# A change to a kernel

A Trainium2 kernel in raw Bass. Each change is traced through the code before it is run; then its result is given, and at the end why.

## The inputs

From the reference program:

~~~python
D_MODEL = 1024
BATCH = 1
SEQ = 2048
DEPTH = 1
MIX_WIDTH = D_MODEL
RET_WIDTH = MIX_WIDTH // 2
CONV_WIDTH = MIX_WIDTH - RET_WIDTH
RET_HEADS = 4
RET_HEAD_DIM = RET_WIDTH // RET_HEADS
CHUNK = 128
CONV_KERNEL = 31
MEM_LEN = 256
XATTN_HEADS = 4
XATTN_HEAD_DIM = D_MODEL // XATTN_HEADS
D_FF = 4 * D_MODEL
ROPE_THETA = 10000.0
EPS = 1e-6
IN_COLS = 4 * RET_WIDTH + 2 * CONV_WIDTH
kernel_name = "hybrid_retention_conformer_xattn_block"
_drawn_inputs = setup_inputs
def setup_inputs(seed: int = 0) -> dict:
    key = jax.random.key(seed)
    ks = jax.random.split(key, 24)
    f32 = jnp.float32
    def nrm(k, shape, scale):
        return jax.random.normal(k, shape, f32) * scale
    def gain(k, shape):
        return 1.0 + 0.05 * jax.random.normal(k, shape, f32)
    g0 = 1.0 - 2.0 ** (-5.0 - np.arange(RET_HEADS, dtype=np.float32))
    base_logit = jnp.asarray(np.log(g0) - np.log1p(-g0), f32)
    return {
        "x": jax.random.normal(ks[0], (BATCH, SEQ, D_MODEL), f32),
        "mem": jax.random.normal(ks[1], (BATCH, MEM_LEN, D_MODEL), f32),
        "positions": jnp.broadcast_to(jnp.arange(SEQ, dtype=jnp.int32), (BATCH, SEQ)),
        "mix_norm_w": gain(ks[2], (DEPTH, D_MODEL)),
        "w_in": nrm(ks[3], (DEPTH, D_MODEL, IN_COLS), D_MODEL ** -0.5),
        "ret_decay_f": base_logit[None] + 0.1 * jax.random.normal(ks[4], (DEPTH, RET_HEADS), f32),
        "ret_decay_b": base_logit[None] + 0.1 * jax.random.normal(ks[5], (DEPTH, RET_HEADS), f32),
        "ret_gn_w": gain(ks[6], (DEPTH, RET_WIDTH)),
        "ret_gn_b": nrm(ks[7], (DEPTH, RET_WIDTH), 0.02),
        "conv_w": nrm(ks[8], (DEPTH, CONV_KERNEL, 1, CONV_WIDTH), CONV_KERNEL ** -0.5),
        "conv_b": nrm(ks[9], (DEPTH, CONV_WIDTH), 0.02),
        "conv_ln_w": gain(ks[10], (DEPTH, CONV_WIDTH)),
        "conv_ln_b": nrm(ks[11], (DEPTH, CONV_WIDTH), 0.02),
        "w_out": nrm(ks[12], (DEPTH, MIX_WIDTH, D_MODEL), MIX_WIDTH ** -0.5),
        "xattn_norm_w": gain(ks[13], (DEPTH, D_MODEL)),
        "mem_norm_w": gain(ks[14], (DEPTH, D_MODEL)),
        "w_xq": nrm(ks[15], (DEPTH, D_MODEL, D_MODEL), D_MODEL ** -0.5),
        "w_xkv": nrm(ks[16], (DEPTH, D_MODEL, 2 * D_MODEL), D_MODEL ** -0.5),
        "w_xo": nrm(ks[17], (DEPTH, D_MODEL, D_MODEL), D_MODEL ** -0.5),
        "mlp_norm_w": gain(ks[18], (DEPTH, D_MODEL)),
        "w_ff1": nrm(ks[19], (DEPTH, D_MODEL, D_FF), D_MODEL ** -0.5),
        "w_ff2": nrm(ks[20], (DEPTH, D_FF, D_MODEL), D_FF ** -0.5),
        "final_norm_w": gain(ks[21], (D_MODEL,)),
    }
def setup_inputs(seed=0):
    import zlib
    import numpy as np
    out = dict(_drawn_inputs(seed))
    spreads = {}
    factors = {'ret_gn_w': 2.829,
     'ret_gn_b': 7.245,
     'conv_b': 3.812,
     'conv_ln_b': 6.903,
     'xattn_norm_w': 8.0,
     'mem_norm_w': 8.0,
     'mlp_norm_w': 6.601}
    for name, (base, spread) in spreads.items():
        noise = np.random.default_rng([zlib.crc32(name.encode()), seed]).standard_normal(out[name].shape)
        drawn = base * np.exp(spread * noise) if base else spread * noise
        out[name] = __import__('jax').numpy.asarray(drawn.astype(out[name].dtype))
    for name, factor in factors.items():
        out[name] = (out[name] * factor).astype(out[name].dtype)
    return out
~~~

## The kernel

This version passes the check below. Parts that the changes do not touch are left out, as marked.

~~~python
from contextlib import ExitStack
import numpy as np
import concourse.bass as bass
from concourse import mybir
F32 = mybir.dt.float32
F32R = mybir.dt.float32r
I32 = mybir.dt.int32
ALU = mybir.AluOpType
ACT = mybir.ActivationFunctionType
AX = mybir.AxisListType
P = 128
ROPE_THETA = 10000.0
EPS = 1e-6
MAGIC = 1.5 * 2.0 ** 23
TWO_PI_PARTS = (6.28125, 0.0019340515136718750, 1.2556440196931362e-06)
def build(nc, x, mem, positions, mix_norm_w, w_in, ret_decay_f, ret_decay_b, ret_gn_w, ret_gn_b,
          conv_w, conv_b, conv_ln_w, conv_ln_b, w_out, xattn_norm_w, mem_norm_w,
          w_xq, w_xkv, w_xo, mlp_norm_w, w_ff1, w_ff2, final_norm_w, rope_freq, out):
    S, D = x.shape[1], x.shape[2]
    M = mem.shape[1]
    KT = D // P
    NC = 512
    NS = S // NC
    HALF = S // 2
    NH = HALF // NC
    R = ret_gn_w.shape[1]
    CW = conv_b.shape[1]
    CT = CW // P
    TAPS = conv_w.shape[1]
    PAD = TAPS // 2
    HEADS = ret_decay_f.shape[1]
    HD = R // HEADS
    CH = S // P
    XH = 4
    XHD = D // XH
    FF = w_ff1.shape[2]
    FG = FF // D
    KSCALE = float(HD) ** -0.5
    XSCALE = float(XHD) ** -0.5
    assert HD == P and CT == HEADS == XH == NS == 4 and KT == 8 and NH == 2 and M == 2 * P and TAPS == 31
    G_MEM = NS * KT
    G_PROJ = G_MEM + KT
    PROJ = [("a", 16, 4), ("V", 0, 1), ("b", 20, 4), ("V", 1, 1), ("q", 0, 4), ("K", 0, 1),
            ("k", 4, 4), ("K", 1, 1), ("v", 8, 4), ("g", 12, 4)]
    GP = sum(b[2] for b in PROJ)
    BP = len(PROJ)
    CUM = [sum(b[2] for b in PROJ[:i]) for i in range(BP + 1)]
    G_HALF0 = G_PROJ + HEADS * GP
    G_XQ = NH * KT
    G_XO = G_XQ + XH * 8
    G_FF = G_XO + NH * KT
    G_PER_HALF = G_FF + FG * 2 * NH * KT
    J_HALF0 = HEADS * BP
    J_XQ, J_XO, J_FF = KT, 2 * KT, 3 * KT
    J_PER_HALF = J_FF + FG * 2 * KT
    N_PER_HALF = KT + FG * KT
    H_XQ, H_XO, H_FF = 16, 32, 48
    H_PER_HALF = H_FF + FG * 16
    Q_PER_HALF = 48
    xT_d = nc.dram_tensor("xT_d", [KT, P, NS, NC], F32).ap()
    proj_d = nc.dram_tensor("proj_d", [16, P, S], F32).ap()
    conv_d = nc.dram_tensor("conv_d", [CT, P, S], F32).ap()
    y_d = nc.dram_tensor("y_d", [KT, P, S], F32).ap()
    k_d = nc.dram_tensor("k_d", [KT, P, 2, M], F32).ap()
    v_d = nc.dram_tensor("v_d", [KT, P, 2, M], F32).ap()
    tab_d = nc.dram_tensor("tab_d", [2, P, S], F32).ap()
    es = ExitStack()
    with es:
        def sem(name):
            return es.enter_context(nc.semaphore(name))
        def alloc(stack, name, shape, dt):
            return stack.enter_context(nc.sbuf_tensor(name, shape, dt))
        ident = alloc(es, "ident", [P, P], F32)
        mean_mat = alloc(es, "mean_mat", [P, P], F32)
        sel = alloc(es, "sel", [P, P], F32)
        vec = alloc(es, "vec", [P, 60], F32)
        taps = alloc(es, "taps", [P, TAPS * CT], F32)
        cols = alloc(es, "cols", [P, 8], F32)
        eps, freq, half_pi, io_c = cols[:, 0:1], cols[:, 1:2], cols[:, 2:3], cols[:, 3:5]
        dec = alloc(es, "dec", [P, 2, HEADS], F32)
        lg = alloc(es, "lg", [P, 6, 2, HEADS], F32)
        zeta = alloc(es, "zeta", [P, 2, HEADS], F32)
        gch = alloc(es, "gch", [P, 2, HEADS], F32)
        junk = alloc(es, "junk", [P, 8], F32)
        mx, nb, sm, ri = (alloc(es, n, [P, 8], F32) for n in ("mx", "nb", "sm", "ri"))
        alloc(es, "to_4096", [P, 40], F32)
        wraw = alloc(es, "wraw", [P, 2, KT, P], F32)
        whi = alloc(es, "whi", [P, 2, KT, P], F32R)
        wlo = alloc(es, "wlo", [P, 2, KT, P], F32R)
        V_MIX, V_MEM, V_XN, V_MLP, V_FIN, V_CB, V_LNW, V_LNB, V_GNW, V_GNB = 0, 8, 16, 24, 32, 40, 44, 48, 52, 56
        ps = es.enter_context(nc.psum_tensor("ps", [P, 8, NC], F32))
        with ExitStack() as s1:
            xhi = alloc(s1, "xhi", [P, KT, NS, NC], F32R)
            xlo = alloc(s1, "xlo", [P, KT, NS, NC], F32R)
            rs = alloc(s1, "rs", [P, NS, NC], F32)
            rsm = alloc(s1, "rsm", [P, M], F32)
            mhi = alloc(s1, "mhi", [P, KT, M], F32R)
            mlo = alloc(s1, "mlo", [P, KT, M], F32R)
            with ExitStack() as s0:
                xt = alloc(s0, "xt", [P, 2, 4, D // 2], F32)
                memt = alloc(s0, "memt", [P, 2, D], F32)
                gap = alloc(s0, "gap", [P, NC + 2 * PAD], F32)
                xf = alloc(s0, "xf", [P, 4, NC], F32)
                sq0 = alloc(s0, "sq0", [P, 2, NC], F32)
                vrow, trow = xf[:, 0, 0:P], xf[:, 1, 0:P]
            kz = alloc(s1, "kz", [P, 4, M], F32)
            khl = alloc(s1, "khl", [P, 4, 2, M], F32R)
            ang = alloc(s1, "ang", [P, NC], F32)
            turns = alloc(s1, "turns", [P, NC], F32)
            pos_i = alloc(s1, "pos_i", [P, NC], I32)
            upad = alloc(s1, "upad", [P, S + 2 * PAD], F32)
            acc = alloc(s1, "acc", [P, S], F32)
            st = alloc(s1, "st", [P, NS, NC], F32)
        with ExitStack() as s2:
            def b2(name, shape=(P, S), dt=F32):
                return alloc(s2, name, list(shape), dt)
            qb_, qsb, vb, gb = (b2(n) for n in ("q_in", "q_sw", "v_in", "g_in"))
            q_rot_b, k_rot_b, q_f, q_b = (b2(n) for n in ("q_rot", "k_rot", "q_f", "q_b"))
            k_tok, v_tok, v_f, v_b = (b2(n, (P, CH, P)) for n in ("k_tok", "v_tok", "v_f", "v_b"))
            sT = b2("sT", (P, CH, P))
            io_t = sT[:, 0:3, :]
            y_b = b2("y_b", (P, NS, NC))
            st_f = b2("st_f", (P, CH, P))
            dmask = b2("dmask", (P, HEADS, P))
            xi_f, xi_b = b2("xi_f", (P, HEADS, P)), b2("xi_b", (P, HEADS, P))
            rec = b2("rec", (P, NC))
            st_b = b2("st_b", (P, CH, P))
            io_s = b2("io_s", (P, 2, P))
            cos_t, sin_t = b2("cos_t"), b2("sin_t")
            kb_, ksb = b2("k_in"), b2("k_sw")
            sg = b2("sg", (P, NS, NC))
            w1 = b2("w1", (P, 2, NC))
            cv = b2("cv", (P, CT, NC))
            cv_w = b2("cv_w", (P, 2, NC))
            cv_r = b2("cv_r", (P, NC))
        with ExitStack() as s3:
            def b3(name, shape, dt=F32, stack=s3):
                return alloc(stack, name, list(shape), dt)
            with ExitStack() as over:
                y_stage = b3("y_stage", (P, KT, NH, NC), F32, over)
            bhi, ahi, alo = (b3(n, (P, KT, NH, NC), F32R) for n in ("bhi", "ahi", "alo"))
            with ExitStack() as over:
                zfin = b3("zfin", (P, KT, NH, NC), F32, over)
            blo = b3("blo", (P, KT, NH, NC), F32R)
            res = b3("res", (P, KT, NH, NC))
            kh = b3("kh", (P, 2, 2, M), F32R)
            vh = b3("vh", (P, 2, 2, 2, P), F32R)
            with ExitStack() as over:
                rows = b3("rows", (P, 2, D), F32, over)
            pth, ptl = b3("pth", (P, 2, NC), F32R), b3("ptl", (P, 2, NC), F32R)
            rstd = b3("rstd", (P, NH, NC))
            sq = b3("sq", (P, 2, NC))
            ssq = b3("ssq", (P, NH, NC))
            z = b3("z", (P, 2, NC))
            pr = sq[:, :, :].rearrange("p u (t m) -> p u t m", t=2)
            Y_ORDER = [4, 5, 6, 7, 0, 1, 2, 3]
        phase = sem("phase")
        passed = sem("passed")
        consts = sem("consts")
        vec_in, vec_mm, vec_ok = sem("vec_in"), sem("vec_mm"), sem("vec_ok")
        w_full = [sem("w_full0"), sem("w_full1")]
        w_scaled = sem("w_scaled")
        w_hi = sem("w_hi")
        w_ready = sem("w_ready")
        mm_done = sem("mm_done")
        bank_free = sem("bank_free")
        x_in = [sem("x_in0"), sem("x_in1")]
        mem_in = sem("mem_in")
        hi0, sq0_done, ssq_done = sem("hi0"), sem("sq0_done"), sem("ssq_done")
        xf_done = sem("xf_done")
        xf_st = [sem(f"xf_st{n}") for n in range(4)]
        stat_mm, stat_sq, stat_rc = sem("stat_mm"), sem("stat_sq"), sem("stat_rc")
        sig_done, u_done, pad_ok = sem("sig_done"), sem("u_done"), sem("pad_ok")
        conv_step, acc_st = sem("conv_step"), sem("acc_st")
        st_st = [sem(f"st_st{n}") for n in range(NS)]
        kv_hi, kv_lo, vt_mm0 = sem("kv_hi"), sem("kv_lo"), sem("vt_mm0")
        kv_st = [sem(f"kv_st{n}") for n in range(4)]
        G0 = 4
        def released(eng, g):
            eng.wait_ge(bank_free, g + 1 + G0)
        def wait_alone(eng, which, value):
            eng.wait_ge(which, value)
            eng.sem_inc(passed, 1)
        def leave_phase(eng):
            eng.drain().then_inc(phase, 1)
        def end_phase(eng, n):
            leave_phase(eng)
            eng.wait_ge(phase, 5 * n)
        def start_at_one(eng, *semaphores):
            for which in semaphores:
                eng.sem_inc(which, 1)
        block = es.enter_context(nc.Block())
        l_q, l_qs, l_k, l_ks, l_v, l_g = (sem(n) for n in ("l_q", "l_qs", "l_k", "l_ks", "l_v", "l_g"))
        tab_in, tab, tab_sin, tab_st = (sem(n) for n in ("tab_in", "tab", "tab_sin", "tab_st"))
        dec_in, iot, dec_dve, dec_act = (sem(n) for n in ("dec_in", "iot", "dec_dve", "dec_act"))
        l_tab, dpos, dlin, zero_st = sem("l_tab"), sem("dpos"), sem("dlin"), sem("zero_st")
        p_qs, p_ks, p_qf = sem("p_qs"), sem("p_ks"), sem("p_qf")
        r_q, r_k, q_rot, k_rot = sem("r_q"), sem("r_k"), sem("q_rotd"), sem("k_rotd")
        kt_mm, vt_mm, kt_ev, vt_ev = sem("kt_mm"), sem("vt_mm"), sem("kt_ev"), sem("vt_ev")
        v2 = sem("v2")
        kvf_mm, kvb_mm, f_scan, b_scan = sem("kvf_mm"), sem("kvb_mm"), sem("f_scan"), sem("b_scan")
        s_mm, s_ev, y_mm, y_ev = sem("s_mm"), sem("s_ev"), sem("y_mm"), sem("y_ev")
        me_mm, cen, sqd, va_mm, std = sem("me_mm"), sem("cen"), sem("sqd"), sem("va_mm"), sem("std")
        rc, bc_mm, y_mul, y_aff, y_out = (sem(n) for n in ("rc", "bc_mm", "y_mul", "y_aff", "y_out"))
        sgd, gate, y_st = sem("sgd"), sem("gate"), sem("y_st")
        c_in, c_me, c_cen, c_sq, c_va, c_std, c_rc, c_mul, c_gat, c_sig, c_out, c_st = (
            sem(n) for n in ("c_in", "c_me", "c_cen", "c_sq", "c_va", "c_std", "c_rc", "c_mul", "c_gat", "c_sig", "c_out", "c_st"))
        y_in = [sem(f"y_in{k}") for k in range(KT)]
        r_in = [sem(f"r_in{k}") for k in range(KT)]
        ysp_hi, ysp_lo = sem("ysp_hi"), sem("ysp_lo")
        hi_done, lo_done, z_up = sem("hi_done"), sem("lo_done"), sem("z_up")
        sq_done, ss_zero, ss_done = sem("sq_done"), sem("ss_zero"), sem("ss_done")
        n_mm, n_sq, n_rc = sem("n_mm"), sem("n_sq"), sem("n_rc")
        kv_in = sem("kv_in")
        sc_mm, mx_done, nb_done, p_exp, ri_done, p_nrm = (sem(n) for n in ("sc_mm", "mx_done", "nb_done", "p_exp", "ri_done", "p_nrm"))
        pt_mm, pt_hi, pt_lo, o_hi = (sem(n) for n in ("pt_mm", "pt_hi", "pt_lo", "o_hi"))
        zf, f_tr, f_cp = sem("zf"), sem("f_tr"), sem("f_cp")
        f_st = [sem("f_st0"), sem("f_st1")]
        @block.sync
        def _(sp):
            start_at_one(sp, *xf_st)
            def load_weights(j, slot, src):
                sp.wait_ge(w_ready, j + 1)
                sp.dma_start(wraw[:, slot, :, :], src.rearrange("(k p) m -> p k m", p=P)).then_inc(w_full[slot], 16)
            xr = x.rearrange("b (n s p) d -> n p (b s) d", s=4, p=P)
            for s in range(2):
                sp.dma_start(xt[:, s, :, :], xr[0, :, :, s * (D // 2):(s + 1) * (D // 2)]).then_inc(x_in[s], 16)
            sp.wait_ge(x_in[0], 16)
            sp.dma_start(memt[:, :, :], mem.rearrange("b (s p) d -> p (b s) d", p=P)).then_inc(mem_in, 16)
            sp.dma_start(freq[:, :], rope_freq).then_inc(tab_in, 16)
            sp.dma_start(dec[:, 0, :], ret_decay_f[0:1, :].to_broadcast([P, HEADS])).then_inc(dec_in, 16)
            sp.dma_start(dec[:, 1, :], ret_decay_b[0:1, :].to_broadcast([P, HEADS])).then_inc(dec_in, 16)
            def proj_weights(c, b):
                kind, col, _ = PROJ[b]
                if kind == "K":
                    src = w_xkv[0, :, bass.ds((2 * c + col) * P, P)]
                elif kind == "V":
                    src = w_xkv[0, :, bass.ds((KT + 2 * c + col) * P, P)]
                else:
                    src = w_in[0, :, bass.ds((c + col) * P, P)]
                load_weights(BP * c + b, b % 2, src)
            proj_weights(0, 0)
            proj_weights(0, 1)
            with sp.Fori(0, NS) as n:
                for k in range(KT):
                    sp.wait_ge(xf_done, KT * n + k + 1)
                    sp.dma_start(xT_d[k, :, n, :], xf[:, k % 4, :]).then_inc(xf_st[k % 4], 16)
            for b in range(2, BP):
                proj_weights(0, b)
            with sp.Fori(1, HEADS) as c:
                for b in range(BP):
                    proj_weights(c, b)
            for s in range(4):
                sp.wait_ge(xf_st[s], 1 + 16 * NS * KT // 4)
            H2 = P // 2
            def load_k(h):
                sp.dma_start(kb_[:, :], proj_d[4 + h]).then_inc(l_k, 16)
                sp.dma_start(ksb[0:H2, :], proj_d[4 + h, H2:P]).then_inc(l_ks, 16)
                sp.dma_start(ksb[H2:P, :], proj_d[4 + h, 0:H2]).then_inc(l_ks, 16)
            def load_v(h):
                sp.dma_start(vb[:, :], proj_d[8 + h]).then_inc(l_v, 16)
            def load_q(h):
                sp.dma_start(qb_[:, :], proj_d[h]).then_inc(l_q, 16)
                sp.dma_start(qsb[0:H2, :], proj_d[h, H2:P]).then_inc(l_qs, 16)
                sp.dma_start(qsb[H2:P, :], proj_d[h, 0:H2]).then_inc(l_qs, 16)
            def load_g(h):
                sp.dma_start(gb[:, :], proj_d[12 + h]).then_inc(l_g, 16)
            def load_conv(n):
                sp.dma_start(cv[:, :, :], conv_chunk(conv_d, n)).then_inc(c_in, 16)
            def conv_chunk(d, n):
                return d[:, :, n * NC:(n + 1) * NC].rearrange("c p n -> p c n")
            sp.wait_ge(mm_done, G_PROJ + GP * (HEADS - 1) + CUM[8])
            sp.wait_ge(tab_st, 1 + 32 * HEADS)
            sp.dma_start(sin_t[:, :], tab_d[0]).then_inc(l_tab, 16)
            sp.dma_start(cos_t[:, :], tab_d[1]).then_inc(l_tab, 16)
            for n in range(4):
                sp.wait_ge(kv_st[n], 1 + 16 * HEADS)
            for n in range(NS):
                sp.wait_ge(st_st[n], 1 + 16 * 4)
            load_k(0)
            sp.wait_ge(mm_done, G_HALF0)
            load_v(0)
            load_q(0)
            load_g(0)
            for n in range(NS):
                sp.wait_ge(st_st[n], 1 + 16 * 4 * HEADS)
            sp.wait_ge(acc_st, 1 + 16 * HEADS)
            leave_phase(sp)
            sp.wait_ge(phase, 5 * 1)
            load_conv(0)
            for s in range(2):
                load_weights(J_HALF0 + s, s, w_out[0, :, s * P:(s + 1) * P])
            sp.wait_ge(k_rot, 1)
            load_k(1)
            sp.wait_ge(vt_mm, 4)
            load_v(1)
            sp.wait_ge(q_rot, 1)
            load_q(1)
            for h in range(HEADS):
                if h + 1 < HEADS:
                    sp.wait_ge(gate, 4 * (h + 1))
                    load_g(h + 1)
                if h + 2 < HEADS:
                    sp.wait_ge(k_rot, h + 2)
                    load_k(h + 2)
                    sp.wait_ge(vt_mm, 4 * (h + 2))
                    load_v(h + 2)
                    sp.wait_ge(q_rot, h + 2)
                    load_q(h + 2)
                if h + 1 == HEADS:
                    sp.wait_ge(q_rot, HEADS)
                    sp.wait_ge(vt_mm, 4 * HEADS)
                    sp.wait_ge(gate, 4 * HEADS)
                    sp.wait_ge(y_st, 16 * (HEADS - 1))
                    for k in Y_ORDER[:KT - 1]:
                        sp.dma_start(y_stage[:, k, :, :].rearrange("p a b -> p (a b)"), y_d[k, :, 0:HALF]).then_inc(y_in[k], 16)
                sp.wait_ge(y_out, 4 * (h + 1))
                n = NH if h + 1 == HEADS else 0
                sp.dma_start(y_d[h, :, n * NC:S], y_b[:, n:NS, :].rearrange("p a b -> p (a b)")).then_inc(y_st, 16)
                sp.wait_ge(c_out, CT * (h + 1))
                sp.dma_start(conv_chunk(y_d[HEADS:HEADS + CT], h), cv[:, :, :]).then_inc(c_st, 16)
                if h + 1 < HEADS:
                    sp.wait_ge(c_st, 16 * (h + 1))
                    load_conv(h + 1)
            sp.wait_ge(y_st, 16 * HEADS)
            sp.wait_ge(c_st, 16 * HEADS)
            leave_phase(sp)
            for h in range(2):
                J = J_HALF0 + J_PER_HALF * h
                with sp.Fori(1 - h, KT // 2) as i:
                    for s in range(2):
                        load_weights(J + 2 * i + s, s, w_out[0, :, bass.ds((2 * i + s) * P, P)])
                with sp.Fori(0, KT // 2) as i:
                    for s in range(2):
                        load_weights(J + J_XQ + 2 * i + s, s, w_xq[0, :, bass.ds((2 * i + s) * P, P)])
                with sp.Fori(0, KT // 2) as i:
                    for s in range(2):
                        load_weights(J + J_XO + 2 * i + s, s, w_xo[0, :, bass.ds((2 * i + s) * P, P)])
                with sp.Fori(0, FG) as g:
                    with sp.Fori(0, KT // 2) as i:
                        for s in range(2):
# ... lines 342 to 348 left out
        def _(pool):
# ... lines 350 to 375 left out
            def proj_split(c, b):
                first = isinstance(c, int) and b < 2
                used = G_PROJ + GP * c + (CUM[b - 1] if b >= 2 else CUM[BP - 1 + b] - GP)
                split_weights(BP * c + b, 16 * (5 * c + b // 2) + 16, b % 2, None if first else used,
                              V_MEM if PROJ[b][0] in "KV" else V_MIX, BP * c + b)
# ... lines 381 to 394 left out
            def swapped_k(h):
                pool.wait_ge(l_ks, 32 * h + 32)
                pool.tensor_tensor(ksb[:, :], ksb[:, :], sin_t[:, :], ALU.mult).then_inc(p_ks, 1)
            def swapped_q(h):
                pool.wait_ge(l_qs, 32 * h + 32)
                pool.tensor_tensor(qsb[:, :], qsb[:, :], sin_t[:, :], ALU.mult).then_inc(p_qs, 1)
            def decayed_q(h):
                pool.wait_ge(q_rot, h + 1)
                if not isinstance(h, int) or h:
                    pool.wait_ge(y_mm, 4 * h)
                for dst, xi in ((q_f, xi_f), (q_b, xi_b)):
                    pool.tensor_tensor(dst[:, :].rearrange("p (c q) -> p c q", q=P),
                                       q_rot_b[:, :].rearrange("p (c q) -> p c q", q=P),
                                       xi[:, bass.ds(h, 1), :].to_broadcast([P, CH, P]), ALU.mult).then_inc(p_qf, 1)
            def silu(h):
                for i in range(4):
                    pool.wait_ge(sgd, 4 * h + i + 1)
                    pool.tensor_tensor(sg[:, i, :], gb[:, i * NC:(i + 1) * NC], sg[:, i, :], ALU.mult).then_inc(gate, 1)
            def gated(h):
                for i in range(4):
                    pool.wait_ge(gate, 4 * h + i + 1)
                    pool.wait_ge(y_aff, 4 * h + i + 1)
                    dst = y_stage[:, HEADS - 1, i, :] if isinstance(h, int) and h == HEADS - 1 and i < NH else y_b[:, i, :]
                    pool.tensor_tensor(dst, y_b[:, i, :], sg[:, i, :], ALU.mult).then_inc(y_out, 1)
            def conv_silu(h):
                for c in range(CT):
                    pool.wait_ge(c_sig, CT * h + c + 1)
                    pool.tensor_tensor(cv[:, c, :], cv[:, c, :], (w1 if c < 2 else cv_w)[:, c % 2, :], ALU.mult).then_inc(c_out, 1)
# ... lines 423 to 459 left out
            for h in range(2):
                J = J_HALF0 + J_PER_HALF * h
                G = G_HALF0 + G_PER_HALF * h
                N = J_HALF0 + N_PER_HALF * h
                L = 16 * (J_HALF0 // 2) + 16 * (J_PER_HALF // 2) * h + 16
# ... lines 465 to 486 left out
        def _(pe):
# ... lines 488 to 501 left out
            def bank_ready(g):
                pe.wait_ge(bank_free, g + 1)
# ... lines 504 to 549 left out
            def key_tokens(h):
                pe.wait_ge(k_rot, h + 1)
                for i in range(4):
                    for c in range(4):
                        cc = 4 * i + c
                        last = pe.transpose(ps[:, 4 + i, c * P:(c + 1) * P], k_rot_b[:, cc * P:(cc + 1) * P], ident[:, :])
                    last.then_inc(kt_mm, 1)
            def value_tokens(h):
                pe.wait_ge(l_v, 16 * h + 16)
                for i in range(4):
                    pe.wait_ge(kt_ev, 4 * h + i + 1)
                    for c in range(4):
                        cc = 4 * i + c
                        last = pe.transpose(ps[:, 4 + i, c * P:(c + 1) * P], vb[:, cc * P:(cc + 1) * P], ident[:, :])
                    last.then_inc(vt_mm, 1)
# ... lines 565 to 604 left out
            def norms(h):
                pe.wait_ge(c_in, 16 * h + 16)
                pe.wait_ge(cen, 4 * h + 4)
                for c in range(CT):
                    last = pe.matmul(ps[:, 1, :], mean_mat[:, :], cv[:, c, :], start=(c == 0), stop=(c == CT - 1))
                last.then_inc(c_me, 1)
                for i in range(4):
                    pe.wait_ge(sqd, 4 * h + i + 1)
                    pe.matmul(ps[32 * i:32 * i + 32, 0, :], mean_mat[:, 0:32], w1[:, i % 2, :], start=True, stop=True).then_inc(va_mm, 1)
                for c in range(CT):
                    pe.wait_ge(c_sq, CT * h + c + 1)
                    pe.matmul(ps[:, 2, :], mean_mat[:, :], cv_w[:, c % 2, :], start=(c == 0), stop=(c == CT - 1)).then_inc(c_va, 1)
            def spread(h):
                pe.wait_ge(rc, h + 1)
                for i in range(4):
                    pe.matmul(ps[:, 4 + i, :], sel[32 * i:32 * i + 32, :], rec[32 * i:32 * i + 32, :], start=True, stop=True).then_inc(bc_mm, 1)
# ... lines 621 to 633 left out
            def stats(h, count, first):
                pe.wait_ge(ss_done, 2 + count)
                if first is not None:
                    first()
                for n in range(NH):
                    pe.matmul(ps[:, 4 + n, :], mean_mat[:, :], ssq[:, n, :], start=True, stop=True).then_inc(n_mm, 1)
            for h in range(2):
                G = G_HALF0 + G_PER_HALF * h
                J = J_HALF0 + J_PER_HALF * h
                H = H_PER_HALF * h
                def product(i, g, j, hi, lo, ready, order=range(KT)):
                    for s in range(2):
                        for n in range(NH):
                            bank_ready(g + 4 * i + 2 * s + n)
                            gemm(2 * s + n, s, lambda k: hi[:, k, n, :], lambda k: lo[:, k, n, :], NC,
                                 ready if s == 0 and n == 0 else None, order, j + 2 * i + s if n == 0 else None)
                def mix(i, h=h, ready=None):
                    product(i, G_HALF0 + G_PER_HALF * h, J_HALF0 + J_PER_HALF * h, ahi, alo, ready, Y_ORDER)
                def split_done(k, h=h):
                    pe.wait_ge(ysp_lo, KT * h + Y_ORDER.index(k) + 1)
# ... lines 654 to 658 left out
                with pe.Fori(0, XH) as hh:
                    for r in range(2):
                        for n in range(NH):
                            bank_ready(G + G_XQ + 8 * hh + 2 * r + n)
                            gemm(2 * r + n, r, lambda k: bhi[:, k, n, :], lambda k: blo[:, k, n, :], NC,
                                 (lambda k: pe.wait_ge(lo_done, H + 2 * k + 2)) if r == n == 0 else None,
                                 block=J + J_XQ + 2 * hh + r if n == 0 else None)
                    U = 16 * h + 4 * hh
                    pe.wait_ge(kv_in, 128 * h + 32 * hh + 32)
                    def scores(u):
# ... lines 669 to 671 left out
                        for t in range(2):
                            o = ps[:, 4 + u % 2, t * M:(t + 1) * M]
                            tt = 2 * (u % 2) + t
                            for r in range(2):
                                a, b = (q[:, 6 + r, n, tt * P:(tt + 1) * P] for q in (ahi, alo))
                                pe.matmul(o, a, kh[:, r, 0, :], start=(r == 0), stop=False)
                                pe.matmul(o, a, kh[:, r, 1, :], start=False, stop=False)
                                last = pe.matmul(o, b, kh[:, r, 0, :], start=False, stop=(r == 1))
                        last.then_inc(sc_mm, 1)
                    def turn_probs(u):
                        pe.wait_ge(p_nrm, 2 * U + 2 * u + 2)
                        pe.wait_ge(pt_lo, U + u + 1)
                        for m in range(2):
                            for t in range(2):
                                last = pe.transpose(ps[:, 6 + u % 2, (2 * m + t) * P:(2 * m + t + 1) * P],
                                                    pr[:, u % 2, t, m * P:(m + 1) * P], ident[:, :])
                        last.then_inc(pt_mm, 1)
                    def outputs(n):
                        pe.wait_ge(pt_lo, U + 2 * n + 4)
                        for d in range(2):
                            bank_ready(G + G_XQ + 8 * hh + 4 + 2 * n + d)
                            o = ps[:, 2 * n + d, :]
                            for m in range(2):
                                pe.matmul(o, vh[:, d, 0, m, :], pth[:, m, :], start=(m == 0), stop=False)
                                pe.matmul(o, vh[:, d, 0, m, :], ptl[:, m, :], start=False, stop=False)
                                last = pe.matmul(o, vh[:, d, 1, m, :], pth[:, m, :], start=False, stop=(m == 1))
                            last.then_inc(mm_done, 1)
# ... lines 699 to 709 left out
                with pe.Fori(0, KT // 2) as i:
                    product(i, G + G_XO, J + J_XO, ahi, alo, lambda k: released(pe, G + G_XQ + 8 * (k // 2) + 6 + k % 2))
                stats(h, Q_PER_HALF * h + 32, lambda: pe.wait_ge(p_exp, 32 * h + 32 + 4))
                with pe.Fori(0, FG) as g:
                    with pe.Fori(0, KT // 2) as i:
                        product(i, G + G_FF + 32 * g, J + J_FF + 16 * g, bhi, blo,
                                lambda k: pe.wait_ge(lo_done, H + H_XO + 2 * k + 2))
                    with pe.Fori(0, KT // 2) as i:
                        product(i, G + G_FF + 32 * g + 16, J + J_FF + 16 * g + KT, ahi, alo,
                                lambda k: pe.wait_ge(lo_done, H + H_FF + 16 * g + 2 * k + 2))
                stats(h, Q_PER_HALF * h + 48, lambda: pe.wait_ge(n_sq, 6 * h + 4))
# ... lines 721 to 735 left out
        def _(act):
# ... lines 737 to 773 left out
            with act.Fori(0, HEADS) as c:
                G = G_PROJ + GP * c
                def last_of(b):
                    released(act, G + CUM[b + 1] - 1)
                def store_proj(b, tile):
                    for n in range(NS):
                        released(act, G + CUM[b] + n)
                        act.dma_start(proj_d[tile + c, :, n * NC:(n + 1) * NC], st[:, n, :]).then_inc(st_st[n], 16)
                def high(b, slot):
                    act.wait_ge(kv_st[slot], 1 + 16 * c)
                    if slot < 2:
                        act.wait_ge(vt_mm0, 2 * c + slot + 1)
                        act.activation(khl[:, slot, 0, :], ps[:, 6 + slot, 0:M], ACT.Copy).then_inc(kv_hi, 1)
                    else:
                        last_of(b)
                        act.activation(khl[:, slot, 0, :], kz[:, slot, :], ACT.Copy).then_inc(kv_hi, 1)
                def store_kv(slot, order):
                    act.wait_ge(kv_lo, 1 + 4 * c + order + 1)
                    dst = (v_d if slot < 2 else k_d)[2 * c + slot % 2]
                    act.dma_start(dst, khl[:, slot, :, :].bitcast(F32)).then_inc(kv_st[slot], 16)
# ... lines 794 to 826 left out
            def key_evac(h):
                act.wait_ge(kvb_mm, 4 * h)
                for i in range(4):
                    act.wait_ge(kt_mm, 4 * h + i + 1)
                    act.activation(k_tok[:, 4 * i:4 * i + 4, :].rearrange("p c d -> p (c d)"), ps[:, 4 + i, :], ACT.Copy).then_inc(kt_ev, 1)
            def value_evac(h):
                act.wait_ge(y_mm, 4 * h)
                for i in range(4):
                    act.wait_ge(vt_mm, 4 * h + i + 1)
                    act.activation(v_tok[:, 4 * i:4 * i + 4, :].rearrange("p c d -> p (c d)"), ps[:, 4 + i, :], ACT.Copy).then_inc(vt_ev, 1)
            def weighted_values(h):
                act.wait_ge(vt_ev, 4 * h + 4)
                if not isinstance(h, int) or h:
                    wait_alone(act, kvb_mm, 4 * h)
                act.activation(v_f[:, :, :], v_tok[:, :, :], ACT.Copy, scale=zeta[:, 0, bass.ds(h, 1)]).then_inc(v2, 1)
                act.activation(v_b[:, :, :], v_tok[:, :, :], ACT.Copy, scale=zeta[:, 1, bass.ds(h, 1)]).then_inc(v2, 1)
            def affine(h):
                for i in range(4):
                    wait_alone(act, y_mul, 1 + 4 * h + i + 1)
                    act.activation(y_b[:, i, :], y_b[:, i, :], ACT.Identity, bias=vec[:, bass.ds(V_GNB + h, 1)],
                                   scale=vec[:, bass.ds(V_GNW + h, 1)]).then_inc(y_aff, 1)
            def gates(h):
                act.wait_ge(l_g, 16 * h + 16)
                act.wait_ge(y_out, 4 * h)
                for i in range(4):
                    act.activation(sg[:, i, :], gb[:, i * NC:(i + 1) * NC], ACT.Sigmoid).then_inc(sgd, 1)
                act.wait_ge(y_st, 16 * h)
                for i in range(4):
                    act.wait_ge(y_mm, 4 * h + i + 1)
                    act.activation(y_b[:, i, :], ps[:, 4 + i, :], ACT.Copy).then_inc(y_ev, 1)
# ... lines 857 to 874 left out
            def conv_gates(h):
                for c in range(CT):
                    w, b = vec[:, V_LNW + c:V_LNW + c + 1], vec[:, V_LNB + c:V_LNB + c + 1]
                    act.wait_ge(c_mul, CT * h + c + 1)
                    act.activation((w1 if c < 2 else cv_w)[:, c % 2, :], cv[:, c, :], ACT.Sigmoid, bias=b, scale=w).then_inc(c_gat, 1)
                for c in range(CT):
                    w, b = vec[:, V_LNW + c:V_LNW + c + 1], vec[:, V_LNB + c:V_LNB + c + 1]
                    act.wait_ge(c_gat, CT * h + c + 1)
                    act.activation(cv[:, c, :], cv[:, c, :], ACT.Identity, bias=b, scale=w).then_inc(c_sig, 1)
# ... lines 884 to 911 left out
            def split_high(h, tiles):
                for k in tiles:
                    if k != HEADS - 1:
                        act.wait_ge(y_in[k], 16 * h + 16)
                    elif h == 0:
                        act.wait_ge(y_out, 4 * (HEADS - 1) + NH)
                    else:
                        act.wait_ge(y_in[k], 16)
                    act.activation(ahi[:, k, :, :], y_stage[:, k, :, :], ACT.Copy).then_inc(ysp_hi, 1)
            def load_residual(k, h):
                act.dma_start(res[:, k, :, :], xT_d[k, :, bass.ds(2 * h, 2), :]).then_inc(r_in[k], 16)
# ... lines 923 to 929 left out
            for h in range(2):
                G = G_HALF0 + G_PER_HALF * h
                H = H_PER_HALF * h
                Q = Q_PER_HALF * h
                def residual(i, u, hb, qb):
                    for s in range(2):
                        for n in range(NH):
                            e = 4 * i + 2 * s + n
                            released(act, u + 4 * i + 2 * s + n)
                            act.activation(bhi[:, 2 * i + s, n, :], res[:, 2 * i + s, n, :], ACT.Copy).then_inc(hi_done, 1)
                            wait_alone(act, ss_done, qb + e + 1)
                            act.activation(sq[:, n, :], res[:, 2 * i + s, n, :], ACT.Square).then_inc(sq_done, 1)
                def norm_sqrt(count):
                    for n in range(NH):
                        act.wait_ge(n_mm, 6 * h + count + n + 1)
                        act.activation(rstd[:, n, :], ps[:, 4 + n, :], ACT.Sqrt, bias=eps[:, :], scale=P / D).then_inc(n_sq, 1)
# ... lines 946 to 948 left out
                with act.Fori(0, XH) as hh:
                    U = 16 * h + 4 * hh
# ... lines 951 to 954 left out
                    for r in range(2):
                        for n in range(NH):
                            e = 4 * hh + 2 * r + n
                            released(act, G + G_XQ + 8 * hh + 2 * r + n)
                            act.activation(ahi[:, 6 + r, n, :], z[:, n, :], ACT.Copy).then_inc(hi_done, 1)
                    def o_high(n):
                        for d in range(2):
                            act.wait_ge(mm_done, G + G_XQ + 8 * hh + 4 + 2 * n + d + 1)
                            act.activation(ahi[:, 2 * hh + d, n, :], ps[:, 2 * n + d, :], ACT.Copy).then_inc(o_hi, 1)
                    def exponents(u):
                        act.wait_ge(nb_done, U + u + 1)
                        for t in range(2):
                            c = 2 * u + t
                            act.activation(pr[:, u % 2, t, :], ps[:, 4 + u % 2, t * M:(t + 1) * M], ACT.Exp, bias=nb[:, c:c + 1],
                                           scale=XSCALE, accum_out=sm[:, c:c + 1]).then_inc(p_exp, 1)
                    def probs_high(u):
                        act.wait_ge(pt_mm, U + u + 1)
                        act.activation(pth[:, :, (u % 2) * M:(u % 2 + 1) * M],
                                       ps[:, 6 + u % 2, :].rearrange("p (m k) -> p m k", m=2), ACT.Copy).then_inc(pt_hi, 1)
# ... lines 974 to 989 left out
                def hidden_high(g):
                    with act.Fori(0, KT // 2) as i:
                        for s in range(2):
                            for n in range(NH):
                                e = 4 * i + 2 * s + n
                                act.wait_ge(z_up, 64 * h + 16 * g + e + 1)
                                act.activation(ahi[:, 2 * i + s, n, :], z[:, n, :], ACT.Copy).then_inc(hi_done, 1)
                with act.Fori(0, FG - 1) as g:
                    hidden_high(g)
# ... lines 999 to 1034 left out
        def _(dve):
# ... lines 1036 to 1039 left out
            def step(ins, n):
                ins.then_inc(dec_dve, 1)
                dve.wait_ge(dec_dve, n)
# ... lines 1043 to 1080 left out
            with dve.Fori(0, HEADS) as c:
                G = G_PROJ + GP * c
                def evac(b, n, dst):
                    g = CUM[b] + n
                    dve.wait_ge(mm_done, G + g + 1)
                    dve.tensor_tensor(dst, ps[:, g % 4, :], rs[:, n, :], ALU.mult).then_inc(bank_free, 1)
                def evac_kv(b, slot):
                    g = CUM[b]
                    dve.wait_ge(mm_done, G + g + 1)
                    dve.tensor_tensor(kz[:, slot, :], ps[:, g % 4, 0:M], rsm[:, :], ALU.mult).then_inc(bank_free, 1)
                def low(slot, order):
                    dve.wait_ge(kv_hi, 4 * c + order + 1)
                    src = ps[:, 6 + slot, 0:M] if slot < 2 else kz[:, slot, :]
                    dve.tensor_tensor(khl[:, slot, 1, :], src, khl[:, slot, 0, :], ALU.subtract).then_inc(kv_lo, 1)
# ... lines 1095 to 1111 left out
                def turn(m, ins):
                    ins.then_inc(tab, 1)
                    dve.wait_ge(tab, 9 * c + m + 1)
# ... lines 1115 to 1155 left out
            def decay_masks():
                dve.wait_ge(iot, 5)
                dve.tensor_scalar(io_t[:, 1, :], io_t[:, 0, :], 0.0, None, ALU.max).then_inc(dpos, 1)
                dve.wait_ge(dpos, 1)
                step(dve.tensor_scalar(io_t[:, 2, :], io_t[:, 0, :], 0.0, -1.0, ALU.min, ALU.mult), 10)
                for h in range(HEADS):
                    dve.tensor_scalar(dmask[:, h, :], io_t[:, 1, :], lg[:, 5, 0, h:h + 1], None, ALU.mult).then_inc(dlin, 1)
                    dve.wait_ge(dlin, h + 1)
                    step(dve.scalar_tensor_tensor(out=dmask[:, h, :], in0=io_t[:, 2, :], scalar=lg[:, 5, 1, h:h + 1],
                                                  in1=dmask[:, h, :], op0=ALU.mult, op1=ALU.add), 11 + h)
                dve.wait_ge(dec_act, 2 + 4 * HEADS + 1)
                step(dve.tensor_scalar(zeta[:, :, :], zeta[:, :, :], KSCALE, None, ALU.mult), 11 + HEADS)
            def rotate_k(h):
                dve.wait_ge(l_k, 16 * h + 16)
                dve.tensor_tensor(kb_[:, :], kb_[:, :], cos_t[:, :], ALU.mult).then_inc(r_k, 1)
                dve.wait_ge(r_k, h + 1)
                dve.wait_ge(p_ks, h + 1)
                dve.tensor_tensor(k_rot_b[:, :], kb_[:, :], ksb[:, :], ALU.add).then_inc(k_rot, 1)
            def rotate_q(h):
                dve.wait_ge(l_q, 16 * h + 16)
                dve.tensor_tensor(qb_[:, :], qb_[:, :], cos_t[:, :], ALU.mult).then_inc(r_q, 1)
                dve.wait_ge(r_q, h + 1)
                dve.wait_ge(p_qs, h + 1)
                dve.tensor_tensor(q_rot_b[:, :], qb_[:, :], qsb[:, :], ALU.add).then_inc(q_rot, 1)
# ... lines 1180 to 1196 left out
            def masked_scores(h):
                for i in range(4):
                    dve.wait_ge(s_mm, 4 * h + i + 1)
                    dve.tensor_tensor(sT[:, 4 * i:4 * i + 4, :], ps[:, i, :].rearrange("p (c q) -> p c q", c=4),
                                      dmask[:, h, :].unsqueeze(1).to_broadcast([P, 4, P]), ALU.mult).then_inc(s_ev, 1)
# ... lines 1202 to 1214 left out
            def conv_norm(h):
                dve.wait_ge(c_std, 1 + h + 1)
                dve.reciprocal(cv_r[:, :], cv_r[:, :]).then_inc(c_rc, 1)
                dve.wait_ge(c_rc, h + 1)
                for c in range(CT):
                    dve.tensor_tensor(cv[:, c, :], cv[:, c, :], cv_r[:, :], ALU.mult).then_inc(c_mul, 1)
            def split_low(h, tiles):
                for k in tiles:
                    dve.wait_ge(ysp_hi, KT * h + Y_ORDER.index(k) + 1)
                    dve.tensor_tensor(alo[:, k, :, :], y_stage[:, k, :, :], ahi[:, k, :, :], ALU.subtract).then_inc(ysp_lo, 1)
            dve.wait_ge(l_tab, 32)
            rotate_k(0)
# ... lines 1227 to 1233 left out
            def next_rotation(h):
                dve.wait_ge(s_mm, 4 * h + 4)
                dve.wait_ge(p_qf, 2 * h + 2)
                rotate_k(h + 1)
                rotate_q(h + 1)
# ... lines 1239 to 1259 left out
            for h in range(2):
                G = G_HALF0 + G_PER_HALF * h
                H = H_PER_HALF * h
                Q = Q_PER_HALF * h
                def residual(i, g, hb, qb):
                    for s in range(2):
                        for n in range(NH):
                            e = 4 * i + 2 * s + n
                            m = 2 * i + s
                            dve.wait_ge(mm_done, g + e + 1)
                            dve.tensor_tensor(res[:, m, n, :], ps[:, 2 * s + n, :], res[:, m, n, :], ALU.add).then_inc(bank_free, 1)
                            dve.wait_ge(hi_done, hb + e + 1)
                            dve.tensor_tensor(blo[:, m, n, :], res[:, m, n, :], bhi[:, m, n, :], ALU.subtract).then_inc(lo_done, 1)
                            dve.wait_ge(sq_done, qb + e + 1)
                            dve.wait_ge(ss_done, qb + e + 1)
                            dve.tensor_tensor(ssq[:, n, :], ssq[:, n, :], sq[:, n, :], ALU.add).then_inc(ss_done, 1)
                def norm_recip(count):
                    for n in range(NH):
                        dve.wait_ge(n_sq, 6 * h + count + n + 1)
                        dve.reciprocal(rstd[:, n, :], rstd[:, n, :]).then_inc(n_rc, 1)
                    dve.wait_ge(n_rc, 6 * h + count + 2)
                def zero_sums(count, h=h):
                    dve.memset(ssq[:, :, :], 0.0).then_inc(ss_zero, 1)
                    wait_alone(dve, ss_zero, 3 * h + count + 1)
                def first_sums(h):
                    zero_sums(0, h)
                    for k in range(KT):
                        wait_alone(dve, r_in[k], 16 * h + 16)
# ... lines 1288 to 1293 left out
                with dve.Fori(0, XH) as hh:
                    U = 16 * h + 4 * hh
                    for r in range(2):
                        for n in range(NH):
# ... lines 1298 to 1300 left out
                            dve.wait_ge(hi_done, H + H_XQ + 4 * hh + e + 1)
                            dve.tensor_tensor(alo[:, 6 + r, n, :], z[:, n, :], ahi[:, 6 + r, n, :], ALU.subtract).then_inc(lo_done, 1)
                    def row_max(u):
                        c = slice(2 * u, 2 * u + 2)
                        dve.wait_ge(sc_mm, U + u + 1)
                        dve.tensor_reduce(mx[:, c], ps[:, 4 + u % 2, :].rearrange("p (t m) -> p t m", t=2), AX.X, ALU.max).then_inc(mx_done, 1)
                        dve.wait_ge(mx_done, U + u + 1)
                        dve.tensor_scalar(nb[:, c], mx[:, c], -XSCALE, None, ALU.mult).then_inc(nb_done, 1)
                    def normalise(u):
                        dve.wait_ge(p_exp, 2 * U + 2 * u + 6)
                        dve.reciprocal(ri[:, 2 * u:2 * u + 2], sm[:, 2 * u:2 * u + 2]).then_inc(ri_done, 1)
                        dve.wait_ge(ri_done, U + u + 1)
                        for t in range(2):
                            dve.tensor_scalar(pr[:, u % 2, t, :], pr[:, u % 2, t, :], ri[:, 2 * u + t:2 * u + t + 1], None,
                                              ALU.mult).then_inc(p_nrm, 1)
                    def probs_low(u):
                        cols = slice((u % 2) * M, (u % 2 + 1) * M)
                        dve.wait_ge(pt_hi, U + u + 1)
                        dve.tensor_tensor(ptl[:, :, cols], ps[:, 6 + u % 2, :].rearrange("p (m k) -> p m k", m=2),
                                          pth[:, :, cols], ALU.subtract).then_inc(pt_lo, 1)
                    def o_low(n):
                        for d in range(2):
                            dve.wait_ge(o_hi, 16 * h + 4 * hh + 2 * n + d + 1)
                            dve.tensor_tensor(alo[:, 2 * hh + d, n, :], ps[:, 2 * n + d, :], ahi[:, 2 * hh + d, n, :],
                                              ALU.subtract).then_inc(bank_free, 1)
                    row_max(0)
# ... lines 1327 to 1343 left out
                def hidden(g):
                    with dve.Fori(0, KT // 2) as i:
                        for s in range(2):
                            for n in range(NH):
# ... lines 1348 to 1354 left out
                                dve.wait_ge(hi_done, H + H_FF + 16 * g + e + 1)
                                dve.tensor_tensor(alo[:, 2 * i + s, n, :], z[:, n, :], ahi[:, 2 * i + s, n, :],
                                                  ALU.subtract).then_inc(lo_done, 1)
                def add_hidden(g, squares):
# ... lines 1359 to 1377 left out
                def final_norm(k, n):
                    dve.scalar_tensor_tensor(out=zfin[:, k, n, :], in0=res[:, k, n, :], scalar=vec[:, V_FIN + k:V_FIN + k + 1],
                                             in1=rstd[:, n, :], op0=ALU.mult, op1=ALU.mult).then_inc(zf, 1)
# ... lines 1381 to 1396 left out
_INS = ['x', 'mem', 'positions', 'mix_norm_w', 'w_in', 'ret_decay_f', 'ret_decay_b', 'ret_gn_w', 'ret_gn_b',
        'conv_w', 'conv_b', 'conv_ln_w', 'conv_ln_b', 'w_out', 'xattn_norm_w', 'mem_norm_w',
        'w_xq', 'w_xkv', 'w_xo', 'mlp_norm_w', 'w_ff1', 'w_ff2', 'final_norm_w']
def kernel(**inputs):
# ... lines 1401 to 1404 left out
    for name in _INS:
        a = np.ascontiguousarray(inputs[name])
        arrays[f"in_{name}"] = a
        args.append(nc.dram_tensor(f"in_{name}", a.shape, mybir.dt.from_np(a.dtype), kind="ExternalInput").ap())
# ... lines 1409 to 1411 left out
    args.append(nc.dram_tensor("rope_freq", (2 * half, 1), F32, kind="ExternalInput").ap())
    out = nc.dram_tensor("out", (1, 2048, 1024), F32, kind="ExternalOutput").ap()
# ... lines 1414 to 1417 left out
~~~

## The check

Each version is built for the chip and then run in the instruction-level simulator with its race detector on. The run must end, and the outputs must be finite and agree with the reference within bounds. A version can fail by a data race, a semaphore race, a deadlock, NaN or inf, wrong values, a read of memory that it has not written, or a refusal by the build. The simulator fills memory that was never written with NaN and refuses most reads of bytes that still belong to an earlier tile. The race detector takes semaphore waits and drains, with what follows from them, as order. Queue order serves between TensorE's matmuls and transposes, except in the row-tile case below; on another engine it does not order a compute instruction's write after an earlier compute instruction's read, whatever the distance. It also counts as data races, when nothing orders them, two engines on one PSUM bank and 32-partition quadrant, reads included; two matmuls from different row tiles of one tiling mode into one bank and quadrant; and two Pool instructions in which different Q7 cores both read or both write the same 16 partitions, the cores being counted from each operand's start partition. A wait on an engine's compute instruction covers its earlier compute instructions. Most reads of SBUF or PSUM bytes last written under another tensor's name are refused, padding included.

## Change 1, to the kernel above

~~~diff
--- before.py
+++ after.py
@@ -83,14 +83,20 @@
         gch = alloc(es, "gch", [P, 2, HEADS], F32)
         junk = alloc(es, "junk", [P, 8], F32)
         mx, nb, sm, ri = (alloc(es, n, [P, 8], F32) for n in ("mx", "nb", "sm", "ri"))
-        alloc(es, "to_4096", [P, 40], F32)
+        LINE = 16
+        def skip(stack, name, lines):
+            alloc(stack, name, [P, lines * LINE], F32)
         wraw = alloc(es, "wraw", [P, 2, KT, P], F32)
+        alloc(es, "to_512", [P, 40], F32)
         whi = alloc(es, "whi", [P, 2, KT, P], F32R)
+        skip(es, "before_wlo", 1)
         wlo = alloc(es, "wlo", [P, 2, KT, P], F32R)
         V_MIX, V_MEM, V_XN, V_MLP, V_FIN, V_CB, V_LNW, V_LNB, V_GNW, V_GNB = 0, 8, 16, 24, 32, 40, 44, 48, 52, 56
         ps = es.enter_context(nc.psum_tensor("ps", [P, 8, NC], F32))
         with ExitStack() as s1:
+            skip(s1, "before_xhi", 5)
             xhi = alloc(s1, "xhi", [P, KT, NS, NC], F32R)
+            skip(s1, "before_xlo", 1)
             xlo = alloc(s1, "xlo", [P, KT, NS, NC], F32R)
             rs = alloc(s1, "rs", [P, NS, NC], F32)
             rsm = alloc(s1, "rsm", [P, M], F32)
@@ -138,7 +144,12 @@
                 return alloc(stack, name, list(shape), dt)
             with ExitStack() as over:
                 y_stage = b3("y_stage", (P, KT, NH, NC), F32, over)
-            bhi, ahi, alo = (b3(n, (P, KT, NH, NC), F32R) for n in ("bhi", "ahi", "alo"))
+            bhi = b3("bhi", (P, KT, NH, NC), F32R)
+            skip(s3, "before_ahi", 3)
+            ahi = b3("ahi", (P, KT, NH, NC), F32R)
+            skip(s3, "before_alo", 1)
+            alo = b3("alo", (P, KT, NH, NC), F32R)
+            skip(s3, "before_blo", 5)
             with ExitStack() as over:
                 zfin = b3("zfin", (P, KT, NH, NC), F32, over)
             blo = b3("blo", (P, KT, NH, NC), F32R)
~~~

### Trace

1. The hunks in order.
- Hunk 1 (root stack): the 40-word pad moves from before `wraw` to after it, so `wraw` moves down 160 B and `whi` stays. A 64 B pad is put before `wlo`.
- Hunk 1 (`s1`): 5 lines (320 B) go before `xhi` and 1 line (64 B) before `xlo`.
- Hunk 2 (`s3`): 3 lines (192 B) go before `ahi`, 1 (64 B) before `alo`, 5 (320 B) before `zfin`/`blo`.
- No instruction, semaphore, shape or PSUM bank changes. Only SBUF addresses move, so the question is which buffers of one stack now share bytes with another stack's.

2. Names, alignment and operands. `before_wlo`, `before_xhi`, `before_xlo`, `before_ahi`, `before_alo`, `before_blo` and `to_512` are distinct, and every move is a multiple of 4 B. The Trainium skill's SBUF page asks for a start at a multiple of the element size, 4 for fp32. Closed by the pad shape `[P, lines * LINE]` in F32.

3. Space. Root, in bytes: 1536 (three matrices) + 240 + 496 + 32 + 32 + 192 + 32 + 32 + 32 + 128 = 2752; +160 pad +24576 weights = 27488; now 27552.
- `s1`: 65536·2 + 8192 + 1024 + 8192·2 = 156672; the tail `kz`…`st` is 4096 + 8192 + 2048·3 + 8312 + 8192·2 = 43128; sum 199800, now 200184. The total goes from 227288 to 227736.
- `s2`: 122880 + 8192 + 68608 = 199680, total 227232.
- `s3`: 196608, now 197184, total 224736.
- The physical size is 224 KiB = 229376. The old total already exceeds 208 KiB, so this build does not hold back the full descriptor scratch. 227736 leaves 1640 B; a small rounding per tensor still fits. No refusal is found.

4. Overlays inside `s3`. Does `zfin` still lie on `blo`? The pad `before_blo` stands before the `over` stack, so both start at one address. `y_stage` still covers exactly `bhi`, as no pad precedes either. `rows` still covers `pth`/`ptl`. These hold.

5. `s3` against `s2`, offsets from the common base. `s2`: `q_in` 0, `q_sw` 8192, `v_in` 16384, `g_in` 24576, `q_rot` 32768, `k_rot` 40960, `q_f` 49152, `q_b` 57344, `k_tok` 65536, `v_b` 90112–98304, `sT` 98304, `y_b` 106496, `st_f` 114688, `dmask` 122880, `st_b` 131072, `io_s` 139264, `cos_t` 140288, `sin_t` 148480, `k_in` 156672, `k_sw` 164864, `sg` 173056, `w1` 181248, `cv` 185344, `cv_w` 193536.
- `ahi` is now 32960–65728: it adds 192 B of `k_tok`. `alo` is 65792–98560: it adds 256 B of `sT`.
- Could an early `split_high` or `split_low` hit a live reader there? PE reads `k_tok` for head 3 ahead of its y products, and `sT` in them. `gates` makes ACT wait `y_mm` up to 16 before it copies the banks, and `split_low` waits `ysp_hi`. If the splits follow `gates(3)`, as the reuse of `q_f` by `ahi` requires, the new bytes are covered. The call order is not printed.

6. Later `s3` buffers. `res` is 131648–164416, touching `st_b`, `io_s`, `cos_t`, `sin_t`, `k_in` as before. `kh` 164416, `vh` 168512, `pth` 172608, `ptl` 176704, `rstd` 180800, `sq` 184896, `ssq` 188992 and `z` 193088–197184 touch the same `s2` tensors as they did 576 B lower. `blo` 98880–131648 gains 576 B of `st_b`, whose last reader is PE before the last `y_mm`. Nothing new in liveness here.

7. `s1` against `s2`, old offsets. `xhi` 0, `xlo` 65536, `rs` 131072, `rsm` 139264–140288, `mhi` 140288–148480, `mlo` 148480–156672, `kz` 156672, `khl` 160768, `ang` 168960, `turns` 171008–173056. So `cos_t` lay exactly on `mhi` and `sin_t` exactly on `mlo`.
- New: `xhi` 320–65856, `xlo` 65920–131456, `rs` 131456–139648, `rsm` 139648–140672, `mhi` 140672–148864, `mlo` 148864–157056, `kz` 157056, `khl` 161152–169344, `ang` 169344, `turns` 171392–173440.
- `s2` has no matching pad. `cos_t` (140288–148480) now covers the last 384 B of `rsm`, columns 160–255. `sin_t` covers the tail of `mhi` and most of `mlo`.

8. When are the tables loaded? SP runs `sp.wait_ge(mm_done, G_PROJ + GP * (HEADS - 1) + CUM[8])` and `sp.wait_ge(tab_st, 1 + 32 * HEADS)`, then both loads, before the phase 1 barrier. CUM[8] = 4+1+4+1+4+1+4+1 = 20, so all K and V products of c = 3 are finished in PE. That frees `mhi` and `mlo`, which PE reads, so the `sin_t` load is safe.

9. Does anything still read `rsm`? `evac_kv` does: `dve.tensor_tensor(kz[:, slot, :], ps[:, g % 4, 0:M], rsm[:, :], ALU.mult)`. For block 7, the last K, g = CUM[7] = 19, and it waits `mm_done` G + 20, the same value SP waits for. On `mm_done` alone the DVE read starts exactly when SP may issue the `cos_t` DMA. The values at c = 0, 1, 2 are lower and harmless; only c = 3 matters.

10. Could PE's bank waits order it? Group 19 is written after the bank's previous user, group 15, is released, so the count proves evacuation through group 15, not 19. The `kv_st` waits, which would follow from `kz` slot 3 being split and stored, come after `sp.dma_start(cos_t[:, :], tab_d[1])`. They protect `load_k` only.

11. Could `tab_st` order it? It does so if DVE's last `turn` of c = 3 is issued after `evac_kv` of block 7. The body of that loop is not printed, so this stays open. The separate `mm_done` wait at CUM[8] would be superfluous if the table chain followed that evacuation, because DVE itself waits the same count there. Its presence suggests the table finishes earlier in the trip.

12. Other early loads. `load_k(0)` writes 156672–173056: `mlo` tail, `kz`, `khl`, `ang`, part of `turns`, after the `kv_st` and `tab_st` waits; it is covered. `load_v`, `load_q`, `load_g` write 0–32768, within the pad and `xhi`, after `mm_done` G_HALF0. `io_s` at 139264 now covers the tail of `rs`, but its writer is not printed.

13. Forecast. Space, names and the `s3` overlays appear sound. The likely fault is the early `cos_t` load landing on the last 384 B of `rsm` while DVE's last `evac_kv` reads it, with no printed wait between them: a data race. The remaining doubt is the unseen place of the table steps in DVE's loop, which could order the two through `tab_st`.

Verdict before the run: it fails with a data race (chance of passing: 30 in 100).

### Result

The version failed with a data race.

~~~text
RaceCondition: Single-core race (core 0)
READ(rsm) without proper synchronization with prior op WRITE(cos_t) that updates l_tab to 32, but this READ only waited on l_tab >= 0. The prior op is SDMA packets on HWDGE queue of SP (qSPDynamicHW) engines 0,1,2,3,4,5,6,7,8,9,10,11,12,13,14,15 (#79 on engine 0).
Prior Instruction I-270 :  SP DMACopy out=[dt.float32@cos_t_set:[[2048, 128], [1, 2048]]] in=[dt.float32@tab_d_set+262144:[[2048, 128], [1, 2048]]] queue=qSPDynamicHW mode=Copy oob_is_err=True cce_op=AluOpType.bypass single_packet=False ant_dge_precooked=True  update:S[l_tab]+=16
Current Instruction I-7801 : DVE TensorTensor wait:S[mm_done]>=R[DVE_tmp_7798] out=[dt.float32@kz_set+768:[[1024, 128], [1, 256]]] in=[dt.float32@ps_set+1536:[[4096, 128], [1, 256]], dt.float32@rsm_set:[[256, 128], [1, 256]]] op=AluOpType.mult  update:S[bank_free]++1
~~~

## Trying a fix

Step 9 found it: I-270 is the `cos_t` load raising `l_tab`; I-7801 is `evac_kv` reading `rsm` into `kz_set+768`, slot 3. Six lines before `st_b` restore step 7's old overlays, realigning `io_s` and `st_b` as well.

~~~diff
--- before.py
+++ after.py
@@ -131,4 +131,5 @@
             xi_f, xi_b = b2("xi_f", (P, HEADS, P)), b2("xi_b", (P, HEADS, P))
             rec = b2("rec", (P, NC))
+            skip(s2, "before_st_b", 6)
             st_b = b2("st_b", (P, CH, P))
             io_s = b2("io_s", (P, 2, P))
~~~

`st_b`, `io_s`, `cos_t` and `sin_t` again start with `rs`, `rsm`, `mhi` and `mlo`, at 131456, 139648, 140672 and 148864; `k_in` starts with `kz`. The `s2` total becomes 227616, below 227736 for `s1`. The s3 buffers keep nearly their old partners; `blo` touches 192 B of `st_b` and `res` tile 1 touches 192 B of `io_s`. Left-out early writes into the `xlo` range and the order of the splits remain the risk. Chance of passing: 87 in 100.

The patched version passed the check.

The run confirms that the six lines cure the race and show no further fault; no chip ran the patched version. The cure moves `cos_t` off the bytes that `rsm` holds and adds no wait. It takes back no line of the change and costs `s2` 384 B, while `s1` still sets the total. The realignment of `io_s` and `st_b` was not tested alone, so its need is not proven. The printed lines show another place to mend: the `kv_st` waits in SP's code would order the `cos_t` load after the read of `rsm` if that load stood after them, but this was not run.

## Why change 1 failed

The deciding rule comes from the check: unordered accesses to the same bytes by a DMA and an engine, at least one of them a write, are a data race. Before the change no order was needed, because `cos_t` began at 140288, where `rsm` ended.

A chip could be harmed too: the Trainium skill's architecture page calls unsynced concurrent access to the same memory a real hazard. If the DMA lands first, cosines replace scale factors. No run shows how often that would happen.

The trace in hindsight. The forecast was right. Steps 7 and 9 decided it; both recount.

Step 10 is false in "They protect `load_k` only": the `kv_st` waits also stand before `load_v(0)`, `load_q(0)`, `load_g(0)` and `leave_phase(sp)`. Its point, that they come after the `cos_t` load, holds.

Step 11 rested on the unprinted table steps and guessed from a seemingly superfluous wait; the message settles that `tab_st` gives no order. Step 5's doubt rested on an unprinted call order. The patched version keeps `k_tok` at 65536 and `sT` at 98304, so the overlaps of 192 B with `ahi` and 256 B with `alo` remain, and it passed with them. Step 6 rested on an unprinted reader of `st_b`, and step 12 left the writer of `io_s` open. The message settles neither; in the patched version `blo` touches only 192 B of `st_b`, and `io_s` lies on `rsm` and no longer on `rs`.

To carry over. When pads are added to one of several stacks that reuse the same SBUF, recompute the offsets in every stack and check each write that can come before the phase barrier, by a DMA or an engine, against the earlier reads and writes of its new bytes, on every engine and not only the one whose count is awaited.
